# A change to a kernel

A Trainium2 kernel in Tile. Each change is traced through the code before it is run; then its result is given, and at the end why.

## The inputs

From the reference program:

~~~python
D_MODEL = 1024
BATCH = 1
SEQ = 256
DEPTH = 2
GRID_W = 64
NA_HEADS = 8
NA_HEAD_DIM = 64
NA_WIN_R = 8
NA_WIN_C = 16
NA_W = NA_HEADS * NA_HEAD_DIM
MLA_HEADS = 4
MLA_Q_RANK = 384
MLA_KV_RANK = 256
MLA_NOPE = 128
MLA_ROPE = 64
MLA_V = 128
MLA_QK = MLA_NOPE + MLA_ROPE
MLA_W = MLA_HEADS * MLA_V
GQA_HEADS = 8
GQA_KV_HEADS = 2
GQA_HEAD_DIM = 64
GQA_WINDOW = 128
GQA_Q_W = GQA_HEADS * GQA_HEAD_DIM
GQA_KV_W = GQA_KV_HEADS * GQA_HEAD_DIM
BLOCK = 128
N_BRANCH = 3
D_FF = 2816
CONV_W = 3
ROPE_THETA = 10000.0
EPS = 1e-6
NEG_INF = -1e30
IN_SPLITS = (3 * NA_W, MLA_Q_RANK, MLA_KV_RANK, MLA_ROPE, GQA_Q_W, 2 * GQA_KV_W, N_BRANCH * D_MODEL)
IN_W = 3 * NA_W + MLA_Q_RANK + MLA_KV_RANK + MLA_ROPE + GQA_Q_W + 2 * GQA_KV_W + N_BRANCH * D_MODEL
DEEPNORM_ALPHA = (2 * DEPTH) ** 0.25
DEEPNORM_BETA = (8 * DEPTH) ** -0.25
LN_EPS = 1e-5
ROPE_THETA_2 = 500000.0
ROPE_FRACTION = 4
RWKV_HEAD_DIM = 64
RWKV_DIM = D_MODEL // 2
RWKV_HEADS = RWKV_DIM // RWKV_HEAD_DIM
def setup_inputs(seed=0):
    out = dict(first_inputs(seed))
    for name, value in second_inputs(seed + 1).items():
        if name != "x":
            out[name + "_2"] = value
    return out
def setup_inputs(seed=0):
    import zlib
    import numpy as np
    out = dict(_drawn_inputs(seed))
    spreads = {}
    factors = {'b_gate': 8.0,
     'na_rpb': 3.345,
     'mla_qa_g': 8.0,
     'mla_kva_g': 6.646,
     'gqa_sink': 8.0,
     'ab_w_up_2': 8.0,
     'ab_a0_2': 8.0,
     'ab_k_k_2': 59.435,
     'ab_k_a_2': 23.604,
     'ab_lnx_g_2': 28.43,
     'ab_lnx_b_2': 26.437}
    for name, (base, spread) in spreads.items():
        noise = np.random.default_rng([zlib.crc32(name.encode()), seed]).standard_normal(out[name].shape)
        drawn = base * np.exp(spread * noise) if base else spread * noise
        out[name] = __import__('jax').numpy.asarray(drawn.astype(out[name].dtype))
    for name, factor in factors.items():
        out[name] = (out[name] * factor).astype(out[name].dtype)
    return out
~~~

## The kernel

This version passes the check below. Parts that the changes do not touch are left out, as marked.

~~~python
import math
from contextlib import ExitStack
import numpy as np
import concourse.bass as bass
import concourse.tile as tile
from concourse import mybir
from concourse._compat import with_exitstack
F32 = mybir.dt.float32
F32R = mybir.dt.float32r
AF = mybir.ActivationFunctionType
OP = mybir.AluOpType
AX = mybir.AxisListType
PSUM = bass.MemoryType.PSUM
P = 128
T = 256
D = 1024
KT = D // P
# ... lines 18 to 24 left out
C_GQ, C_GKV, C_GATE = 2240, 2752, 3008
R_COLS = 1824
def _layout(parts):
    at, out = 0, {}
    for name, width in parts:
        out[name] = (at, width)
        at += width
# ... lines 32 to 39 stand in the diff
def _const_a():
    a = np.zeros((P, CA_W), np.float32)
    def put(name, x):
        at, w = CA[name]
        a[:x.shape[0], at:at + w] = x.reshape(x.shape[0], w)
    put("ident", np.eye(P, dtype=np.float32))
    f = np.float32
    inv = (f(1.0) / (f(10000.0) ** (np.arange(0, 64, 2, dtype=f) / f(64)))).astype(f)
    ang = np.arange(T, dtype=f)[:, None] * inv[None, :]
    cos, sin = np.cos(ang).astype(f).T, np.sin(ang).astype(f).T
    put("cos", np.concatenate([cos] * 4))
    put("sin", np.concatenate([-sin, sin] * 2))
    col = np.arange(64)[::-1]
    start = np.clip(col - 8, 0, 48)
    key = np.arange(64)[None, :]
    ok = (key >= start[:, None]) & (key < start[:, None] + 16)
    put("colmask", np.concatenate([np.where(ok, 0.0, NEG).astype(f)] * 2))
    i = np.arange(P)[:, None, None] + 128 * np.arange(2)[None, :, None]
    j = np.arange(T)[None, None, :]
    put("band", np.where(np.abs(i - j) <= 128, 0.0, NEG).astype(f))
    return a
def _const_b():
    a = np.zeros((P, CB_W), np.float32)
    f = np.float32
    def put(name, x):
        at, w = CB[name]
        a[:x.shape[0], at:at + w] = np.asarray(x, f).reshape(x.shape[0], w)
    def both(fn):
        q0 = np.arange(P)[:, None]
        m = [fn(q0, np.arange(P)[None, :]), fn(q0 + P, np.arange(T)[None, :])]
        return np.where(np.concatenate(m, 1), 0.0, NEG).astype(f)
    put("causal", both(lambda i, j: j <= i))
    put("dil", np.concatenate([
# ... lines 73 to 76 left out
    s = np.arange(P)[:, None]
    t = np.arange(P)[None, :]
    put("tri", (s <= t) & (s // 64 == t // 64))
    put("bones", s // 64 == t // 64)
    u = np.arange(64)
# ... lines 82 to 95 stand in the diff
    cos, sin = np.cos(ang).astype(f).T, np.sin(ang).astype(f).T
    put("cos2", np.concatenate([cos, cos]))
    put("sin2", np.concatenate([-sin, sin]))
    return a
def _f(ap):
    return ap.bitcast(F32)
class Core:
    def __init__(self, ctx, tc):
        self.tc, self.nc = tc, tc.nc
        e = ctx.enter_context
        self.cst = e(tc.tile_pool(name="cst", bufs=1))
        self.wp = e(tc.tile_pool(name="wp", bufs=3))
        self.act = e(tc.tile_pool(name="act", bufs=1))
        self.ps = e(tc.tile_pool(name="ps", bufs=1, space=PSUM))
        self.n_w = 0
    def lin(self, shape=(P, 2, T)):
        return self.ps.tile(list(shape), F32, name="lin", tag="lin", bufs=3)
    def bank(self, tag, shape, bufs=2):
        return self.ps.tile(list(shape), F32, name=tag, tag=tag, bufs=bufs)
    def weights(self, kt, cols, srcs):
        nc = self.nc
        raw = self.wp.tile([P, kt, cols], F32, name="raw", tag="raw", bufs=2)
        hi = self.wp.tile([P, kt, cols], F32R, name="whi", tag="whi", bufs=2)
        lo = self.wp.tile([P, kt, cols], F32R, name="wlo", tag="wlo", bufs=2)
        for dst, src in srcs:
            nc.sync.dma_start(dst(raw), src)
        nc.scalar.copy(hi, raw)
        c = int(kt * self.pool_share)
        if c:
            nc.gpsimd.tensor_tensor(lo[:, :c], raw[:, :c], _f(hi[:, :c]), op=OP.subtract)
        nc.vector.tensor_tensor(lo[:, c:], raw[:, c:], _f(hi[:, c:]), op=OP.subtract)
        return hi, lo
    pool_share = 0.25
    def wcols(self, w, k0, kt, c0, cols):
        src = w[k0 * P:(k0 + kt) * P, c0:c0 + cols].rearrange("(k p) n -> p k n", p=P)
        return self.weights(kt, cols, [(lambda r: r, src)])
    def mm3(self, out, w, x, ws, xs, first=True, last=True, w_moves=False):
# ... lines 133 to 149 left out
    def split(self, hi, lo, src):
        self.nc.scalar.copy(hi, src)
        self.nc.vector.tensor_tensor(lo, src, _f(hi), op=OP.subtract)
    def split_scaled(self, hi, lo, src, scale):
        nc = self.nc
        nc.scalar.activation(hi, src, AF.Copy, scale=scale)
        nc.vector.scalar_tensor_tensor(lo, src, scale, _f(hi), op0=OP.mult, op1=OP.subtract)
    def token_sums(self, tiles, w=1, sel=None):
        nc = self.nc
        p = self.bank("tr", (P, 2, w))
        sel = self.ones[:, 0:w] if sel is None else sel
# ... lines 161 to 164 left out
    def rsqrt(self, sums, n, eps, w=1):
        nc = self.nc
        v = self.act.tile([P, 2, w], F32, name="var", tag="var", bufs=4)
        r = self.act.tile([P, 2, w], F32, name="rnat", tag="rnat", bufs=4)
        nc.vector.tensor_scalar(v, sums, 1.0 / n, eps, op0=OP.mult, op1=OP.add)
        nc.gpsimd.tensor_tensor(r, v, self.mhalf[:, None, 0:w].to_broadcast([P, 2, w]), op=OP.pow)
        return r
# ... lines 172 to 181 left out
def back(ap):
    dims = [list(d) for d in ap.ap]
    step, n = dims[-1]
# ... lines 185 to 199 left out
        self.k.nc.vector.tensor_reduce(s, self.p, axis=AX.X, op=OP.add)
        return s
class Rms:
    def __init__(self, k, x, g):
        self.k, self.x, self.g = k, x, g
        self.hi = k.act.tile([P, KT, T], F32R, name="hh", tag="hh")
        self.lo = k.act.tile([P, KT, T], F32R, name="hl", tag="hl")
        self.sums = Sums(k, 1)
    def feed(self, j):
# ... lines 209 to 211 left out
        sq = k.act.tile([P, 2, T], F32, name="sq", tag="sq", bufs=2)
# ... lines 213 to 236 left out
        o = k.act.tile([P, D], F32, name="on", tag=("hh", "hl")[t])
# ... lines 238 to 244 left out
def columns(k, rows, name):
# ... lines 246 to 250 left out
    out, at = [], 0
# ... lines 252 to 262 left out
class First:
# ... lines 264 to 283 left out
    def evac(self, dst, ps, r, n=2, scale=None):
# ... lines 285 to 289 left out
    def transposed(self, p_, rev=False):
        k, nc = self.k, self.k.nc
        tr = k.bank("tr", (P, 2, 2, P))
# ... lines 293 to 301 left out
    def finish(self, y, wbr_rows=None):
        k, nc = self.k, self.k.nc
        yh = self.mp.tile([P, 4, T], F32R, name="yh", tag="yh", bufs=2)
        yl = self.mp.tile([P, 4, T], F32R, name="yl", tag="yl", bufs=2)
        for qt in range(2):
            tr = k.bank("tr", (P, 4, P))
# ... lines 308 to 332 left out
    def small_rms(self, c, n, w):
        k, nc = self.k, self.k.nc
        sq = self.big((n, T), "csq")
# ... lines 336 to 338 left out
    def mixer(self, l, x, rms, then=None):
        k, nc, a, d = self.k, self.k.nc, self.a, self.cols[l]
        w_in = a["w_in"][l]
        with k.tc.tile_pool(name=f"mix{l}", bufs=1) as mp:
# ... lines 343 to 351 left out
            for i in range(3):
# ... lines 353 to 355 left out
                else:
                    def src(c, n):
# ... lines 358 to 379 left out
            rk, rkn = self.small_rms(ct[:, 3:5, :], 2, 256)
# ... lines 381 to 487 left out
            for j in range(2):
# ... lines 489 to 492 left out
                for t in range(2):
                    nc.scalar.activation(vn[:, t, 4 * j:4 * j + 4, :64],
                                         ps[:, t, :].rearrange("p (h d) -> p h d", d=64), AF.Copy,
                                         scale=rn[:, t, :])
            y = mp.tile([P, 2, 512], F32, name="y_nat", tag="y_nat", bufs=1)
            for kv in range(2):
# ... lines 499 to 502 left out
                for j in range(4):
# ... lines 504 to 513 left out
                    for qt in range(2):
                        nc.scalar.activation(pr[:, qt, :], pr[:, qt, :], AF.Exp, bias=nm[:, qt, j:j + 1],
                                             scale=-1.0)
# ... lines 517 to 534 left out
            for hg in range(2):
                nab = big((4, 6, 64), "nab")
                for odd in range(2):
                    for j in range(4):
                        src = bass.AP(tensor=rpb.tensor,
# ... lines 540 to 546 left out
            for hg in range(2):
                pvs = None
                for j in range(4):
# ... lines 550 to 557 left out
                    for qt in range(2):
                        bias = nabs[hg][:, j, 2 * qt:2 * qt + 4, :].rearrange("p r c -> p (r c)")
                        nc.vector.tensor_tensor_reduce(pr[:, qt, :], s[:, qt, :], bias, -1.0, 1e38,
                                                       OP.add, OP.min, nm[:, qt:qt + 1])
                    for qt in range(2):
                        nc.scalar.activation(pr[:, qt, :], pr[:, qt, :], AF.Exp, bias=nm[:, qt:qt + 1],
                                             scale=-1.0)
# ... lines 565 to 578 left out
            for j in range(4):
# ... lines 580 to 583 left out
                xs = x[:, 2 * j:2 * j + 2, :]
# ... lines 585 to 588 left out
        k, nc, a, d, mp = self.k, self.k.nc, self.a, self.cols[l], self.mp
# ... lines 590 to 623 left out
    def ffn(self, l, x, rms, next_g):
# ... lines 625 to 629 left out
        with k.tc.tile_pool(name=f"ffn{l}", bufs=1) as fp:
# ... lines 631 to 636 left out
            for j in range(NF // 2):
                cs = []
                for s in range(2):
# ... lines 640 to 648 left out
                    for f in range(2):
                        i = s * NF + 2 * j + f
                        nc.scalar.activation(c[:, f, :], u[:, f, 1:T + 1], AF.Identity,
                                             bias=d["conv_b"][:, i:i + 1], scale=d["w1"][:, i:i + 1])
# ... lines 653 to 677 left out
def setup(k, a):
# ... lines 679 to 683 left out
    k.ident, k.cos, k.sin, k.colmask, k.band = (get(n) for n in ("ident", "cos", "sin", "colmask", "band"))
    k.ones = k.cst.tile([P, P], F32, name="ones")
    nc.gpsimd.memset(k.ones, 1.0)
    k.mhalf = k.cst.tile([P, 8], F32, name="mhalf")
    nc.gpsimd.memset(k.mhalf, -0.5)
class Norm:
# ... lines 690 to 692 left out
    def feed(self, j, parts):
        k, nc, x = self.k, self.k.nc, self.x
        xs = x[:, 2 * j:2 * j + 2, :]
# ... lines 696 to 709 left out
        sq = k.act.tile([P, 2, T], F32, name="lsq", tag="sq", bufs=2)
# ... lines 711 to 713 left out
    def end(self):
        k, nc, x = self.k, self.k.nc, self.x
        hi = k.act.tile([P, KT, T], F32R, name="hh", tag="hh")
        lo = k.act.tile([P, KT, T], F32R, name="hl", tag="hl")
# ... lines 718 to 720 left out
        sq = k.act.tile([P, 2, 1], F32, name="mu2", tag="var", bufs=4)
        rn = k.act.tile([P, 2, 1], F32, name="rn", tag="rnat", bufs=4)
        nc.vector.tensor_scalar(mv, s, 1.0 / D, None, op0=OP.mult)
        nc.vector.tensor_tensor(sq, mu, mu, op=OP.mult)
# ... lines 725 to 728 left out
        for j in range(4):
            xs = x[:, 2 * j:2 * j + 2, :]
# ... lines 731 to 734 left out
            for t in (2 * j, 2 * j + 1):
                nc.scalar.activation(hi[:, t, :], x[:, t, :], AF.Identity, bias=self.b[:, t:t + 1],
                                     scale=self.g[:, t:t + 1])
# ... lines 738 to 741 left out
class Second:
    def __init__(self, k, a):
# ... lines 744 to 760 left out
        ika = k.cst.tile([P, 4], F32, name="ika")
        nc.vector.tensor_scalar(ika, self.c["ka"], -1.0, 1.0, op0=OP.mult, op1=OP.add)
# ... lines 763 to 768 left out
    def rotary(self, x, n):
# ... lines 770 to 774 left out
        nc.gpsimd.tensor_tensor(x, x, bc(self.b["cos2"][0:32], n), op=OP.mult)
        nc.gpsimd.tensor_tensor(sw, sw, bc(self.b["sin2"][0:32], n), op=OP.mult)
        nc.vector.tensor_tensor(x, x, sw, op=OP.add)
    def causal_pv(self, p, pv, v, tag="tr"):
        k, nc = self.k, self.k.nc
        tr = k.bank(tag, (P, 3, P), 3 if tag == "lin" else 2)
        for i in range(3):
            nc.tensor.transpose(tr[:, i, :], p[:, i * P:(i + 1) * P], k.ident)
        pt = self.mp.tile([P, 3, P], F32, name="pT", tag="pT", bufs=2)
        nc.scalar.copy(pt, tr)
# ... lines 785 to 787 left out
    def normalise(self, y, pv):
        nc, n = self.k.nc, y.shape[1]
        rec = self.mp.tile([P, n], F32, name="rec", tag="rec", bufs=4)
        nc.vector.reciprocal(rec, pv[:, :, 128])
        nc.vector.tensor_tensor(y, pv[:, :, :128], rec[:, :, None].to_broadcast([P, n, 128]), op=OP.mult)
    def to_feat(self, y, yh, yl, n, tag="tr"):
        k, nc = self.k, self.k.nc
        for qt in range(2):
            tr = k.bank(tag, (P, n, P), 3 if tag == "lin" else 2)
            for f in range(n):
                nc.tensor.transpose(tr[:, f, :], y[:, qt, f, :], k.ident)
            k.split(yh[:, :, qt * P:(qt + 1) * P], yl[:, :, qt * P:(qt + 1) * P], tr)
    def rwkv_moba(self, x, rms, w_out_done):
        k, nc, a, c, b = self.k, self.k.nc, self.a, self.c, self.b
        mp = self.mp
        self.rot_bufs = 1
        w_in = a["ab_w_in_2"][0]
# ... lines 805 to 811 stand in the diff
        nc.sync.dma_start(wup[64:65, :], a["ab_w0_2"][0:1, :])
        nc.sync.dma_start(aup[64:128, :], a["ab_a_up_2"][0])
# ... lines 814 to 820 stand in the diff
        def project(c0, cols, dsts):
            w = k.wcols(w_in, 0, KT, c0, cols)
            ps = k.lin()
            for f, (dst, m, mix, om) in enumerate(dsts):
                k.feat(ps[0:m, f, :], w, f * P, h, m=m)
            if st["r"] is None:
                st["r"] = rms.end()
            r = st["r"]
            z = zs[st["n"] % 2]
            st["n"] += 1
            m = dsts[0][1]
            n = len(dsts)
            nc.vector.tensor_tensor(z[0:m, 0:n, 1:T + 1], ps[0:m, 0:n, :], bc(r[0:m, :], n), op=OP.mult)
# ... lines 834 to 840 stand in the diff
        project(1792, 32, [(zl[0:32, 2, :], 32, col(c["mix2"], 0, 32), col(om, 14, 32))])
        rkv = [r4(n) for n in ("r4_", "k4", "v4")]
        for q in (1, 0, 2):
            for j in range(2):
# ... lines 845 to 851 stand in the diff
        for t in range(2):
            p = k.bank("sc", (P, 512))
            nc.tensor.matmul(p, tw[0:65, t * P:(t + 1) * P], wup[0:65, :], start=True, stop=True)
            nc.scalar.activation(sg[:, t, :], p, AF.Sigmoid)
        A = r4("a4")
        for j in range(2):
            p = k.bank("sc", (P, 2, T))
            for f in range(2):
                i = 2 * j + f
                nc.tensor.matmul(p[:, f, :], aup[64:128, i * P:(i + 1) * P], zl[64:128, 0, :], start=True, stop=True)
            for f in range(2):
                i = 2 * j + f
                nc.scalar.activation(A[:, i, :], p[:, f, :], AF.Sigmoid, bias=c["a0"][:, i:i + 1])
        nc.scalar.activation(zl[:, 1, :], zl[:, 1, :], AF.Sigmoid)
        nc.scalar.activation(zl[0:32, 2, :], zl[0:32, 2, :], AF.Sigmoid)
        pp = r4("pp", (4, 4, 65))
        nc.gpsimd.memset(pp[:, :, :, 0:1], 1.0)
        pi = r4("pi")
        for j in range(2):
            p = k.bank("tr", (P, 2, T))
            for f in range(2):
                i = 2 * j + f
                for t in range(2):
                    nc.tensor.matmul(p[:, f, t * P:(t + 1) * P], sg[:, t, i * P:(i + 1) * P], b["tri"],
                                     start=True, stop=True)
            pc = p.rearrange("p f (c t) -> p f c t", t=64)
            nc.scalar.activation(pp[:, 2 * j:2 * j + 2, :, 1:65], pc, AF.Exp, scale=-DECAY)
            nc.scalar.activation(pi[:, 2 * j:2 * j + 2, :], p, AF.Exp, scale=DECAY)
        ch = lambda t: t.rearrange("p f (c t) -> p f c t", t=64)
        sel = b["bones"][:, 0:128:64]
        def head_rows(n, tag="tr"):
            e = r4("ne", (2, 8, 64))
            nc.scalar.copy(e[:, 0], n[:, 0, :, None].to_broadcast([P, 8, 64]))
            nc.vector.tensor_copy(e[:, 1], n[:, 1, :, None].to_broadcast([P, 8, 64]))
            e = e.rearrange("p t h d -> p t (h d)")
            for j in range(2):
                p = k.bank(tag, (P, 2, T))
                for f in range(2):
                    i = 2 * j + f
                    for t in range(2):
                        nc.tensor.transpose(p[:, f, t * P:(t + 1) * P],
                                            e[:, t, i * P:(i + 1) * P], ident)
                yield j, p
        def head_sums(x4):
            p = k.bank("tr", (P, 2, 8))
            for t in range(2):
                for i in range(4):
                    nc.tensor.matmul(p[:, t, 2 * i:2 * i + 2], x4[:, i, t * P:(t + 1) * P], sel, start=True, stop=True)
            return p
        KK = r4("kk")
        for i in range(4):
            nc.gpsimd.tensor_scalar(KK[:, i, :], K[:, i, :], c["kk"][:, i:i + 1], 0.0, op0=OP.mult, op1=OP.add)
        sq = r4("kksq")
        nc.scalar.activation(sq, KK, AF.Square)
        p = head_sums(sq)
        n1 = mp.tile([P, 2, 8], F32, name="n1")
        n2 = mp.tile([P, 2, 8], F32, name="n2")
        nc.vector.tensor_scalar(n1, p, 1e-24, None, op0=OP.max)
# ... lines 910 to 1048 stand in the diff
            for j in range(2):
                w = k.wcols(w_in, 0, KT, R_COLS + q * 512 + j * 256, 256)
                ps = k.lin()
                for f in range(2):
                    k.feat(ps[:, f, :], w, f * P, h)
# ... lines 1054 to 1056 left out
            qk.append(z)
        vb = r4("vb", (2, 4, 129))
        nc.gpsimd.memset(vb[:, :, :, 128:129], 1.0)
        for j in range(2):
            w = k.wcols(w_in, 0, KT, R_COLS + 1024 + j * 256, 256)
            ps = k.lin()
            for t in range(2):
                k.tok(ps[:, t, :], w, 0, 256, h, t)
# ... lines 1065 to 1070 stand in the diff
            pvs = [k.bank("pv", (P, 2, 129), 1), k.bank("lin", (P, 2, 129), 3)]
            for hh in range(2):
                hd = 2 * hp + hh
                q, kx = qk[0][:, hd, :], qk[1][:, hd, :]
                s = k.bank("lin", (P, 384), 3)
# ... lines 1076 to 1079 left out
                for qt, sl in ((0, slice(0, 128)), (1, slice(128, 384))):
                    nc.vector.tensor_tensor_reduce(pr[:, sl], s[:, sl], b["causal"][:, sl], -sc_, 1e38,
                                                   OP.add, OP.min, nm[:, qt:qt + 1])
                for qt, sl in ((0, slice(0, 128)), (1, slice(128, 384))):
                    nc.scalar.activation(pr[:, sl], pr[:, sl], AF.Exp, bias=nm[:, qt:qt + 1], scale=-1.0)
# ... lines 1085 to 1110 stand in the diff
        k, nc = self.k, self.k.nc
        for j in range(4):
            w = k.wcols(w_out, 0, KT, j * 256, 256)
            ps = k.lin()
# ... lines 1115 to 1117 left out
    def dilated(self, x, h, norm):
        k, nc, a, b, mp = self.k, self.k.nc, self.a, self.b, self.mp
        w_in = a["c_w_in_2"][0]
        self.rot_bufs = 3
        yh = mp.tile([P, 8, T], F32R, name="yh")
        yl = mp.tile([P, 8, T], F32R, name="yl")
        sc_ = 128.0 ** -0.5
        for hp in range(4):
            qs = mp.tile([P, 4, 2, T], F32, name="qs", tag="qs", bufs=2)
            for g in range(4):
                w = k.wcols(w_in, 0, KT, g * 1024 + hp * 256, 256)
# ... lines 1129 to 1131 left out
                nc.scalar.copy(qs[:, g], ps)
# ... lines 1133 to 1135 left out
            w = k.wcols(w_in, 0, KT, 4096 + hp * 256, 256)
# ... lines 1137 to 1139 left out
            nc.scalar.copy(vb[:, :, :, :128], ps.rearrange("p t (h d) -> p t h d", d=128))
            y = mp.tile([P, 2, 2, 128], F32, name="y", tag="y", bufs=2)
            pvs = [k.bank("pv", (P, 2, 129), 1), k.bank("lin", (P, 2, 129), 3)]
            for hh in range(2):
# ... lines 1144 to 1164 left out
    def mlp(self, l, x, h, norm):
        k, nc, a = self.k, self.k.nc, self.a
        w1, w2 = a["mlp_w1_2"][l], a["mlp_w2_2"][l]
        with k.tc.tile_pool(name=f"mlp{l}", bufs=1) as mp:
# ... lines 1169 to 1183 left out
        with k.tc.tile_pool(name="rwkv", bufs=1) as self.mp:
# ... lines 1185 to 1199 left out
def tile_kernel(ctx, tc, a, out):
# ... lines 1201 to 1214 left out
    rms = f.ffn(1, x, rms, s.c["final"])
# ... lines 1216 to 1222 left out
def kernel(**inputs):
    import concourse.bacc as _bacc
    import concourse.tile as _tile
    from concourse.bass_utils import run_bass_kernel_spmd as _run
    nc = _bacc.Bacc("TRN2", target_bir_lowering=False, num_devices=1)
    arrays = {f"in_{n}": np.ascontiguousarray(inputs[n]) for n in _INS}
    arrays["in_const_a"] = _const_a()
    arrays["in_const_b"] = _const_b()
# ... lines 1231 to 1237 stand in the diff
~~~

## The check

Each version is built for the chip and then run in the instruction-level simulator with its race detector on. The run must end, and the outputs must be finite and agree with the reference within bounds. A version can fail by a data race, a semaphore race, a deadlock, NaN or inf, wrong values, a read of memory that it has not written, or a refusal by the build. The simulator fills memory that was never written with NaN and refuses most reads of bytes that still belong to an earlier tile. Tile gives a tile its slot at its first write; tiles of one tag take their slots in the order in which the code first writes them, while other ready work may be reordered; a deadlock over slots is found when the kernel is built.

## Change 1, to the kernel above

~~~diff
--- before.py
+++ after.py
@@ -32,8 +32,8 @@
     return out, at
 CA, CA_W = _layout([("ident", 128), ("cos", 256), ("sin", 256), ("colmask", 64), ("band", 512)])
 CB, CB_W = _layout([
-    ("causal", 384), ("tri", 128), ("bones", 128), ("lmask", 128),
-    ("xmask", 5 * 64), ("m1", 64), ("m1t", 64), ("eye", 64), ("cos2", 256), ("sin2", 256),
+    ("causal", 384), ("tri", 128), ("bones", 128), ("strict", 128), ("incl", 64),
+    ("levels", 3 * 128), ("near", 64), ("eye8", 8), ("ones8", 128), ("cos2", 256), ("sin2", 256),
     ("dil", 3 * 384),
 ])
 CB_RWKV, CB_DIL = CB["dil"][0], CB["cos2"][0]
@@ -82,14 +82,16 @@
     strict = u[:, None] < u[None, :]
     incl = u[:, None] <= u[None, :]
     two = lambda m: np.concatenate([m, m], 0)
-    put("lmask", two(np.concatenate([strict, incl], 1)))
+    put("strict", -np.kron(np.eye(2), strict))
+    put("incl", two(incl))
     def level(b):
         r, c = u[:, None], u[None, :]
         return (r // (2 * b) == c // (2 * b)) & (r % (2 * b) >= b) & (c % (2 * b) < b)
-    put("xmask", two(np.concatenate([level(b) for b in (2, 4, 8, 16, 32)], 1)))
-    put("m1", two(level(1)))
-    put("m1t", two(level(1).T))
-    put("eye", two(np.eye(64)))
+    put("levels", np.concatenate([np.kron(np.eye(2), level(b) + np.eye(64)) for b in (8, 16, 32)], 1))
+    at = u[:, None] // 8 == u[None, :] // 8
+    put("near", -two(strict & at).astype(f))
+    put("eye8", np.arange(P)[:, None] % 8 == np.arange(8)[None, :])
+    put("ones8", s // 8 == t // 8)
     half = 16
     inv = (f(500000.0) ** (-np.arange(half, dtype=f) / f(half))).astype(f)
     ang = np.arange(T, dtype=f)[:, None] * inv[None, :]
@@ -805,7 +807,7 @@
         h = (rms.hi, rms.lo)
         ident = k.ident
         def r4(name, shape=(4, T), dt=F32):
-            return mp.tile([P] + list(shape), dt, name=name, tag="r4", bufs=14)
+            return mp.tile([P] + list(shape), dt, name=name, tag="r4", bufs=12)
         wa = r4("wa", (2, 512))
         wup, aup = wa[:, 0, :], wa[:, 1, :]
         nc.sync.dma_start(wup[0:64, :], a["ab_w_up_2"][0])
@@ -814,7 +816,7 @@
         gup = r4("gup", (2, 512))
         nc.sync.dma_start(gup[:, 0, :], a["ab_g_up_2"][0, 0:128, :])
         nc.sync.dma_start(gup[0:32, 1, :], a["ab_g_up_2"][0, 128:160, :])
-        zs = [mp.tile([P, 2, T + 1], F32, name=f"z{i}") for i in range(2)]
+        zs = [mp.tile([P, 2, T + 1], F32, name=f"z{i}", tag="z", bufs=2) for i in range(2)]
         for z in zs:
             nc.gpsimd.memset(z[:, :, 0:1], 0.0)
         st = {"n": 0, "r": None}
@@ -834,7 +836,7 @@
             for f, (dst, m, mix, om) in enumerate(dsts):
                 nc.scalar.activation(dst, z[0:m, f, 1:T + 1], AF.Copy, scale=om)
                 nc.vector.scalar_tensor_tensor(dst, z[0:m, f, 0:T], mix, dst, op0=OP.mult, op1=OP.add)
-        zl = r4("zl", (3, T))
+        zl = r4("zl")
         col = lambda t, i, m=P: t[0:m, i:i + 1]
         mix, om = c["mix"], c["om"]
         project(1536, 256, [(zl[:, 0, :], P, col(mix, 12), col(om, 12)), (zl[:, 1, :], P, col(mix, 13), col(om, 13))])
@@ -845,7 +847,7 @@
                 i = 4 * q + 2 * j
                 project(i * P, 256, [(rkv[q][:, 2 * j + f, :], P, col(mix, i + f), col(om, i + f)) for f in range(2)])
         R, K, V = rkv
-        tw = mp.tile([P, T], F32, name="tw")
+        tw = zl[:, 3, :]
         nc.gpsimd.memset(tw[64:65, :], 1.0)
         nc.scalar.activation(tw[0:64, :], zl[0:64, 0, :], AF.Tanh)
         sg = r4("sg", (2, 512))
@@ -910,139 +912,77 @@
         nc.gpsimd.tensor_tensor(n2, n1, k.mhalf[:, None, :].to_broadcast([P, 2, 8]), op=OP.pow)
         for j, p in head_rows(n2):
             nc.vector.tensor_tensor(KK[:, 2 * j:2 * j + 2, :], KK[:, 2 * j:2 * j + 2, :], p, op=OP.mult)
-        AR = mp.tile([P, 4, 4, 2, 64], F32, name="ar")
-        nc.vector.scalar_tensor_tensor(AR[:, :, :, 0, :], ch(KK), -1.0, pp[:, :, :, 0:64], op0=OP.mult, op1=OP.mult)
-        B = r4("b4")
-        nc.gpsimd.tensor_tensor(B, A, pi, op=OP.mult)
-        nc.vector.tensor_tensor(B, B, KK, op=OP.mult)
-        nc.gpsimd.tensor_tensor(AR[:, :, :, 1, :], ch(R), pp[:, :, :, 1:65], op=OP.mult)
-        for i in range(4):
-            nc.gpsimd.tensor_scalar(A[:, i, :], A[:, i, :], c["ka"][:, i:i + 1], c["ika"][:, i:i + 1],
-                                    op0=OP.mult, op1=OP.add)
-        nc.vector.tensor_tensor(K, K, A, op=OP.mult)
-        KT_ = r4("kt4")
-        nc.vector.tensor_tensor(KT_, K, pi, op=OP.mult)
-        def natural(x4, name):
-            n = r4(name, (4, 4, 64))
-            for t in range(2):
+        halves = [(slice(hf * 64, hf * 64 + 64),) * 2 for hf in range(2)]
+        def r8(name):
+            return mp.tile([P, 4, 4, 128], F32, name=name, tag="r8", bufs=6)
+        def pair(out, w, v):
+            for rw, hc in halves:
+                nc.tensor.matmul(out[rw], w[:, hc], v, start=True, stop=True)
+        AR = mp.tile([P, 4, 4, 2, 64], F32, name="ar", tag="r8", bufs=6)
+        AQ, RQ = AR[:, :, :, 0, :], AR[:, :, :, 1, :]
+        nc.vector.tensor_tensor(AQ, ch(KK), pp[:, :, :, 0:64], op=OP.mult)
+        AP_ = r4("ap")
+        nc.gpsimd.tensor_tensor(AP_, A, pi, op=OP.mult)
+        def off_zero(t):
+            for rw, hc in halves:
+                nc.gpsimd.memset(t[rw, :, :, 64 - hc.start:128 - hc.start], 0.0)
+            return t
+        Bb = off_zero(r8("bb"))
+        for rw, hc in halves:
+            nc.vector.tensor_tensor(Bb[rw, :, :, hc], ch(AP_)[rw], ch(KK)[rw], op=OP.mult)
+        nc.gpsimd.tensor_tensor(RQ, ch(R), pp[:, :, :, 1:65], op=OP.mult)
+        def natural(x8, name):
+            n = r8(name)
+            for i in range(4):
                 p = k.bank("tr", (P, 4, P))
+                for cc in range(4):
+                    nc.tensor.transpose(p[:, cc, :], x8[:, i, cc, :], ident)
+                (nc.scalar.copy if i % 2 else nc.vector.tensor_copy)(n[:, i], p)
+            return n
+        strict = b["strict"].rearrange("p (h s) -> p h s", s=64)
+        m64 = lambda m, n: m[:, None, :].to_broadcast([P, n, 64])
+        def scores(x8, name, also=None):
+            l0, l1 = r8(name), r4(name + "1", (4, 4, 64))
+            ps = []
+            for cc in range(4):
+                p = k.bank(("sc", "tr")[cc % 2], (P, 4, 128))
                 for i in range(4):
-                    nc.tensor.transpose(p[:, i, :], x4[:, i, t * P:(t + 1) * P], ident)
-                for c2 in range(2):
-                    for hf in range(2):
-                        (nc.scalar.copy if hf else nc.vector.tensor_copy)(
-                            n[hf * 64:hf * 64 + 64, 2 * t + c2, :, :],
-                            p[c2 * 64:c2 * 64 + 64, :, hf * 64:hf * 64 + 64])
-            return n
-        Vn, Bn, Kn = natural(V, "vn4"), natural(B, "bn4"), natural(KT_, "kn4")
-        G = r4("g4")
+                    nc.tensor.matmul(p[:, i, :], x8[:, i, cc, :], AR[:, i, cc], start=True, stop=True)
+                if also:
+                    also(cc, p[:, :, 0:64])
+                ps.append(p)
+            for cc, p in enumerate(ps):
+                nc.vector.tensor_tensor(l0[:, cc].rearrange("p f (h s) -> p f h s", s=64),
+                                        p[:, :, None, 0:64].to_broadcast([P, 4, 2, 64]),
+                                        strict[:, None].to_broadcast([P, 4, 2, 64]), op=OP.mult)
+                nc.vector.tensor_tensor(l1[:, cc], p[:, :, 64:128], m64(b["incl"], 4), op=OP.mult)
+            return l0, l1
+        near = r4("near", (4, 4, 64))
+        small = mp.tile([P, 16, 8], F32, name="small")
+        def pick(cc, p):
+            nc.vector.tensor_tensor(near[:, cc], p, m64(b["near"], 4), op=OP.mult)
+            nc.vector.tensor_reduce(small[:, 4 * cc:4 * cc + 4], near[:, cc].rearrange("p f (b t) -> p f t b", t=8),
+                                    axis=AX.X, op=OP.add)
+        LB0, LB1 = scores(Bb, "lb", pick)
+        wide = r4("wide", (16, 8, 8))
+        nc.gpsimd.tensor_tensor(wide, small[:, :, :, None].to_broadcast([P, 16, 8, 8]),
+                                b["eye8"][:, None, None, :].to_broadcast([P, 16, 8, 8]), op=OP.mult)
+        coef = r4("coef", (16, 8, 8))
         for j in range(2):
-            p = k.bank("sc", (P, 2, T))
-            for f in range(2):
-                i = 2 * j + f
-                nc.tensor.matmul(p[:, f, :], gup[:, 0, i * P:(i + 1) * P], zl[:, 1, :], start=True, stop=False)
-                nc.tensor.matmul(p[:, f, :], gup[0:32, 1, i * P:(i + 1) * P], zl[0:32, 2, :], start=False, stop=True)
-            nc.scalar.copy(G[:, 2 * j:2 * j + 2, :], p)
-        for i in range(4):
-            nc.vector.scalar_tensor_tensor(R[:, i, :], R[:, i, :], c["rk"][:, i:i + 1], K[:, i, :],
-                                           op0=OP.mult, op1=OP.mult)
-        for j in range(2):
-            p = k.bank("sc", (P, 2, T))
-            for f in range(2):
-                nc.tensor.matmul(p[:, f, :], b["bones"], R[:, 2 * j + f, :], start=True, stop=True)
-            t = slice(2 * j, 2 * j + 2)
-            nc.vector.tensor_tensor(V[:, t, :], V[:, t, :], p, op=OP.mult)
-        units = [(i, slice(hf * 64, hf * 64 + 64)) for i in range(4) for hf in range(2)]
-        LB = mp.tile([P, 4, 4, 128], F32, name="lb")
-        LK = mp.tile([P, 4, 4, 128], F32, name="lk")
-        Tm = r4("tm", (4, 4, 64))
-        Tt = r4("tt", (4, 4, 64))
-        lmask = b["lmask"][:, None, :].to_broadcast([P, 4, 128])
-        m64 = lambda m, n: m[:, None, :].to_broadcast([P, n, 64])
-        for cc in range(4):
-            t64 = slice(cc * 64, cc * 64 + 64)
-            p = k.bank("sc", (P, 4, 128))
-            for i, rw in units:
-                nc.tensor.matmul(p[rw, i, :], B[rw, i, t64], AR[rw, i, cc, :, :], start=True, stop=True)
-            nc.vector.tensor_tensor(LB[:, cc], p, lmask, op=OP.mult)
-            p = k.bank("tr", (P, 4, 64))
-            for i, rw in units:
-                nc.tensor.matmul(p[rw, i, :], AR[rw, i, cc, 0, :], B[rw, i, t64], start=True, stop=True)
-            nc.vector.tensor_tensor(Tm[:, cc], p, m64(b["m1"], 4), op=OP.mult)
-            nc.vector.tensor_tensor(Tt[:, cc], LB[:, cc, :, 0:64], m64(b["m1t"], 4), op=OP.mult)
-            nc.gpsimd.tensor_tensor(Tm[:, cc], Tm[:, cc], m64(b["eye"], 4), op=OP.add)
-            nc.gpsimd.tensor_tensor(Tt[:, cc], Tt[:, cc], m64(b["eye"], 4), op=OP.add)
-        for cc in range(4):
-            t64 = slice(cc * 64, cc * 64 + 64)
-            p = k.bank("sc", (P, 4, 128))
-            for i, rw in units:
-                nc.tensor.matmul(p[rw, i, :], KT_[rw, i, t64], AR[rw, i, cc, :, :], start=True, stop=True)
-            nc.vector.tensor_tensor(LK[:, cc], p, lmask, op=OP.mult)
-        X = r4("xm", (4, 4, 64))
-        for lv in range(5):
-            for hv in range(2):
-                cs = slice(2 * hv, 2 * hv + 2)
-                flat = lambda t: t[:, cs].rearrange("p c f s -> p (c f) s")
-                p = k.bank("sc", (P, 2, 4, 64))
-                for c2 in range(2):
-                    for i, rw in units:
-                        nc.tensor.matmul(p[rw, c2, i, :], LB[rw, 2 * hv + c2, i, 0:64], Tm[rw, 2 * hv + c2, i, :],
-                                         start=True, stop=True)
-                nc.vector.tensor_tensor(flat(X), p.rearrange("p c f s -> p (c f) s"),
-                                        m64(b["xmask"][:, lv * 64:(lv + 1) * 64], 8), op=OP.mult)
-                if lv < 4:
-                    p = k.bank("tr", (P, 2, 4, 64))
-                    for c2 in range(2):
-                        for i, rw in units:
-                            nc.tensor.matmul(p[rw, c2, i, :], Tt[rw, 2 * hv + c2, i, :], X[rw, 2 * hv + c2, i, :],
-                                             start=True, stop=True)
-                    nc.vector.tensor_tensor(flat(Tm), flat(Tm), p.rearrange("p c f s -> p (c f) s"), op=OP.add)
-                p = k.bank("sc", (P, 2, 4, 64))
-                for c2 in range(2):
-                    for i, rw in units:
-                        nc.tensor.matmul(p[rw, c2, i, :], X[rw, 2 * hv + c2, i, :], Tt[rw, 2 * hv + c2, i, :],
-                                         start=True, stop=True)
-                nc.vector.tensor_tensor(flat(Tt), flat(Tt), p.rearrange("p c f s -> p (c f) s"), op=OP.add)
-        Y = r4("y4")
-        S = None
-        for cc in range(4):
-            t64 = slice(cc * 64, cc * 64 + 64)
-            p = k.bank("sc", (P, 4, 64))
-            for i, rw in units:
-                nc.tensor.matmul(p[rw, i, :], LK[rw, cc, i, 0:64], Vn[rw, cc, i, :], start=True, stop=S is None)
-                if S is not None:
-                    nc.tensor.matmul(p[rw, i, :], AR[rw, i, cc, 0, :], S[rw, i, :], start=False, stop=True)
-            xs = mp.tile([P, 4, 64], F32, name="xs", tag="xs", bufs=2)
-            nc.scalar.copy(xs, p)
-            p = k.bank("sc", (P, 4, 64))
-            for i, rw in units:
-                nc.tensor.matmul(p[rw, i, :], Tt[rw, cc, i, :], xs[rw, i, :], start=True, stop=True)
-            u = mp.tile([P, 4, 64], F32, name="u_", tag="u_", bufs=2)
-            nc.vector.tensor_copy(u, p)
-            if cc < 3:
-                p = k.bank("tr", (P, 4, 64))
-                for i, rw in units:
-                    nc.tensor.matmul(p[rw, i, :], Bn[rw, cc, i, :], u[rw, i, :], start=True, stop=False)
-                    nc.tensor.matmul(p[rw, i, :], Kn[rw, cc, i, :], Vn[rw, cc, i, :], start=False, stop=True)
-                s2 = mp.tile([P, 4, 64], F32, name="s_", tag="s_", bufs=2)
-                last = pp[:, :, cc, 64:65].to_broadcast([P, 4, 64])
-                if S is None:
-                    nc.vector.tensor_tensor(s2, p, last, op=OP.mult)
-                else:
-                    nc.vector.tensor_tensor(s2, p, S, op=OP.add)
-                    nc.vector.tensor_tensor(s2, s2, last, op=OP.mult)
-            p = k.bank("tr", (P, 4, 64))
-            for i, rw in units:
-                if S is not None:
-                    nc.tensor.matmul(p[rw, i, :], S[rw, i, :], AR[rw, i, cc, 1, :], start=True, stop=False)
-                nc.tensor.matmul(p[rw, i, :], u[rw, i, :], LB[rw, cc, i, 64:128], start=S is None, stop=False)
-                nc.tensor.matmul(p[rw, i, :], Vn[rw, cc, i, :], LK[rw, cc, i, 64:128], start=False, stop=True)
-            nc.scalar.copy(Y[:, :, t64], p)
-            if cc < 3:
-                S = s2
+            p = k.bank("tr", (P, 8, 8, 8))
+            nc.tensor.matmul(p.rearrange("p u t s -> p (u t s)"), b["ones8"],
+                             wide[:, 8 * j:8 * j + 8].rearrange("p u t s -> p (u t s)"), start=True, stop=True)
+            nc.scalar.copy(coef[:, 8 * j:8 * j + 8], p)
+        inv8 = mp.tile([P, 16, 8], F32, name="inv8")
+        terms = r4("terms", (8, 16, 8))
+        nc.vector.tensor_copy(inv8[:, :, 0], b["eye8"][:, 0:1].to_broadcast([P, 16]))
+        for t in range(1, 8):
+            nc.vector.tensor_copy(terms[:, t, :, t], b["eye8"][:, t:t + 1].to_broadcast([P, 16]))
+        for t in range(1, 8):
+            nc.vector.tensor_tensor(terms[:, t, :, 0:t], coef[:, :, t, 0:t], inv8[:, :, 0:t], op=OP.mult)
+            nc.vector.tensor_reduce(inv8[:, :, t], terms[:, t, :, 0:t + 1], axis=AX.X, op=OP.add)
+        nc.gpsimd.tensor_tensor(LB0, LB0, ident[:, None, None, :].to_broadcast([P, 4, 4, P]), op=OP.add)
         r = st["r"]
-        for t in range(KT):
-            nc.vector.scalar_tensor_tensor(x[:, t, :], x[:, t, :], c["final"][:, t:t + 1], r, op0=OP.mult, op1=OP.mult)
         qk = []
         for q in range(2):
             z = r4("mq")
@@ -1065,6 +1005,57 @@
             for t in range(2):
                 nc.scalar.activation(vb[:, t, 2 * j:2 * j + 2, :128], ps[:, t, :].rearrange("p (h d) -> p h d", d=128),
                                      AF.Copy, scale=rms.rn[:, t, :])
+        X0, S0, Y = r4("x0", (4, 4, 64)), r4("s0", (4, 4, 64)), r4("y4")
+        Tm, Z = r8("tm"), r8("zm")
+        Tb = k.act.tile([P, 4, 4, 128], F32, name="tb", tag="hl")
+        def by_chunk(tag, w, v):
+            p = k.bank(tag, (P, 4, 128))
+            for i in range(4):
+                nc.tensor.matmul(p[:, i, :], w[:, i, :], v[:, i, :], start=True, stop=True)
+            return p
+        def begin(cc):
+            blocks = lambda t: t.rearrange("p f (b t) -> p f b t", t=8)
+            nc.vector.tensor_tensor(
+                blocks(Tb[:, cc]), inv8[:, 4 * cc:4 * cc + 4, None, :].to_broadcast([P, 4, 16, 8]),
+                b["ones8"].rearrange("p (b t) -> p b t", t=8)[:, None].to_broadcast([P, 4, 16, 8]), op=OP.mult)
+            p = k.bank("tr", (P, 4, 128))
+            for i in range(4):
+                nc.tensor.transpose(p[:, i, :], Tb[:, cc, i, :], ident)
+            nc.scalar.copy(Tm[:, cc], p)
+        def step(lv, cc):
+            p = by_chunk("sc", LB0[:, cc], Tm[:, cc])
+            nc.vector.tensor_tensor(Z[:, cc], p, b["levels"][:, None, lv * 128:(lv + 1) * 128].to_broadcast([P, 4, 128]),
+                                    op=OP.mult)
+            if lv < 2:
+                p = by_chunk("tr", Tb[:, cc], Z[:, cc])
+                nc.scalar.copy(Tm[:, cc], p)
+            p = by_chunk("sc", Z[:, cc], Tb[:, cc])
+            (nc.vector.tensor_copy if cc % 2 else nc.scalar.copy)(Tb[:, cc], p)
+        def values(hv):
+            cs = slice(2 * hv, 2 * hv + 2)
+            for dst, at in ((X0, lambda i, cc: LK0[:, cc, i, :]), (S0, lambda i, cc: Kn[:, i, cc, :])):
+                p = k.bank("tr", (P, 2, 4, 64))
+                for c2 in range(2):
+                    for i in range(4):
+                        pair(p[:, c2, i, :], at(i, 2 * hv + c2), Vn[:, 2 * hv + c2, i, :])
+                nc.scalar.copy(dst[:, cs], p)
+            p = k.bank("tr", (P, 4, 2, 64))
+            for c2 in range(2):
+                for i in range(4):
+                    pair(p[:, i, c2, :], Vb[:, 2 * hv + c2, i, :], LK1[:, 2 * hv + c2, i, :])
+            nc.scalar.copy(ch(Y)[:, :, cs], p)
+        for cc in range(4):
+            begin(cc)
+        for cc in range(4):
+            step(0, cc)
+        Bn = natural(Bb, "bn8")
+        for i in range(4):
+            nc.gpsimd.tensor_scalar(A[:, i, :], A[:, i, :], c["ka"][:, i:i + 1], c["ika"][:, i:i + 1],
+                                    op0=OP.mult, op1=OP.add)
+        nc.vector.tensor_tensor(K, K, A, op=OP.mult)
+        Kb = off_zero(r8("kb"))
+        for rw, hc in halves:
+            nc.vector.tensor_tensor(Kb[rw, :, :, hc], ch(K)[rw], ch(pi)[rw], op=OP.mult)
         y = r4("yb", (2, 4, 128))
         sc_ = 128.0 ** -0.5
         for hp in range(2):
@@ -1085,26 +1076,125 @@
                 self.causal_pv(pr, [pvs[qt][:, hh, :] for qt in range(2)], lambda kt: vb[:, kt, hd, :], "lin")
             for qt in range(2):
                 self.normalise(y[:, qt, 2 * hp:2 * hp + 2, :], pvs[qt])
-        p = head_sums(Y)
-        m1 = mp.tile([P, 2, 8], F32, name="m1")
-        nc.vector.tensor_scalar(m1, p, 1.0 / 64, None, op0=OP.mult)
-        for j, p in head_rows(m1):
+        for cc in range(4):
+            step(1, cc)
+        LK0, LK1 = scores(Kb, "lk")
+        Kn = natural(Kb, "kn8")
+        for cc in range(4):
+            step(2, cc)
+        Vn, Vb = r4("vn4", (4, 4, 64)), off_zero(r8("vb8"))
+        for t in range(2):
+            p = k.bank("tr", (P, 4, P))
+            for i in range(4):
+                nc.tensor.transpose(p[:, i, :], V[:, i, t * P:(t + 1) * P], ident)
+            for c2 in range(2):
+                for rw, hc in halves:
+                    src = p[c2 * 64:c2 * 64 + 64, :, hc]
+                    nc.vector.tensor_copy(Vn[rw, 2 * t + c2], src)
+                    nc.scalar.copy(Vb[rw, 2 * t + c2, :, hc], src)
+        values(0)
+        values(1)
+        G = r4("g4")
+        for j in range(2):
+            p = k.bank("sc", (P, 2, T))
+            for f in range(2):
+                i = 2 * j + f
+                nc.tensor.matmul(p[:, f, :], gup[:, 0, i * P:(i + 1) * P], zl[:, 1, :], start=True, stop=False)
+                nc.tensor.matmul(p[:, f, :], gup[0:32, 1, i * P:(i + 1) * P], zl[0:32, 2, :], start=False, stop=True)
+            nc.scalar.copy(G[:, 2 * j:2 * j + 2, :], p)
+        for i in range(4):
+            nc.vector.scalar_tensor_tensor(R[:, i, :], R[:, i, :], c["rk"][:, i:i + 1], K[:, i, :],
+                                           op0=OP.mult, op1=OP.mult)
+        for j in range(2):
+            p = k.bank("sc", (P, 2, T))
+            for f in range(2):
+                nc.tensor.matmul(p[:, f, :], b["bones"], R[:, 2 * j + f, :], start=True, stop=True)
             t = slice(2 * j, 2 * j + 2)
-            nc.vector.tensor_tensor(Y[:, t, :], Y[:, t, :], p, op=OP.subtract)
-        sq = r4("ysq")
-        nc.scalar.activation(sq, Y, AF.Square)
-        r8 = k.rsqrt(head_sums(sq), 64, 64e-5, 8)
+            nc.vector.tensor_tensor(V[:, t, :], V[:, t, :], p, op=OP.mult)
+        last = lambda rw, n: pp[rw, :, 0:3, 64:65].to_broadcast([n, 4, 3, 64])
+        Ab = off_zero(r8("ab8"))
+        for rw, hc in halves:
+            nc.vector.tensor_tensor(Ab[rw, :, 1:4, hc], AQ[rw, :, 1:4, :], last(rw, 64), op=OP.mult)
+        nc.gpsimd.tensor_tensor(RQ[:, :, 1:4, :], RQ[:, :, 1:4, :], last(slice(0, P), P), op=OP.mult)
+        ub = mp.tile([P, 4, 128], F32, name="ub", tag="z", bufs=2)
+        sb = mp.tile([P, 4, 128], F32, name="sb", tag="z", bufs=2)
+        for t in (ub, sb):
+            nc.gpsimd.memset(t, 0.0)
+        def scan(cc, S):
+            xs, y = X0[:, cc], ch(Y)[:, :, cc, :]
+            if S is not None:
+                p = k.bank("sc", (P, 4, 64))
+                for i in range(4):
+                    pair(p[:, i, :], Ab[:, i, cc, :], S[:, i, :])
+                nc.vector.tensor_tensor(xs, xs, p, op=OP.subtract)
+            p = k.bank("sc", (P, 4, 64))
+            for i in range(4):
+                pair(p[:, i, :], Tb[:, cc, i, :], xs[:, i, :])
+            u = mp.tile([P, 4, 64], F32, name="u_", tag="u_", bufs=1)
+            nc.vector.tensor_copy(u, p)
+            for rw, hc in halves:
+                nc.scalar.copy(ub[rw, :, hc], p[rw])
+            if S is not None:
+                p = k.bank("tr", (P, 4, 64))
+                for i in range(4):
+                    pair(p[:, i, :], sb[:, i, :], RQ[:, i, cc, :])
+                nc.vector.tensor_tensor(y, y, p, op=OP.add)
+            nS = None
+            if cc < 3:
+                if S is not None:
+                    nc.gpsimd.tensor_tensor(S, S, pp[:, :, cc - 1, 64:65].to_broadcast([P, 4, 64]), op=OP.mult)
+                    nc.gpsimd.tensor_tensor(S0[:, cc], S0[:, cc], S, op=OP.add)
+                p = k.bank("sc", (P, 4, 64))
+                for i in range(4):
+                    pair(p[:, i, :], Bn[:, i, cc, :], u[:, i, :])
+                nS = S0[:, cc]
+                nc.vector.tensor_tensor(nS, nS, p, op=OP.add)
+                for rw, hc in halves:
+                    nc.scalar.copy(sb[rw, :, hc], nS[rw])
+            p = k.bank("tr", (P, 4, 64))
+            for i in range(4):
+                pair(p[:, i, :], ub[:, i, :], LB1[:, cc, i, :])
+            nc.vector.tensor_tensor(y, y, p, op=OP.add)
+            return nS
+        ysq = r4("ysq")
+        def head_norm(t):
+            tt = slice(t * P, (t + 1) * P)
+            y = Y[:, :, tt]
+            p = k.bank("tr", (P, 4, P))
+            nc.tensor.matmul(p, b["bones"], y, start=True, stop=True)
+            nc.vector.scalar_tensor_tensor(y, p, -1.0 / 64, y, op0=OP.mult, op1=OP.add)
+            nc.scalar.activation(ysq[:, :, tt], y, AF.Square)
+            p = k.bank("tr", (P, 8))
+            for i in range(4):
+                nc.tensor.matmul(p[:, 2 * i:2 * i + 2], ysq[:, i, tt], sel, start=True, stop=True)
+            v = mp.tile([P, 8], F32, name="yv", tag="yv", bufs=2)
+            nc.vector.tensor_scalar(v, p, 1.0 / 64, 64e-5, op0=OP.mult, op1=OP.add)
+            nc.gpsimd.tensor_tensor(v, v, k.mhalf, op=OP.pow)
+            e = r4("ye", (8, 64))
+            nc.scalar.copy(e, v[:, :, None].to_broadcast([P, 8, 64]))
+            e = e.rearrange("p h d -> p (h d)")
+            p = k.bank("tr", (P, 4, P))
+            for i in range(4):
+                nc.tensor.transpose(p[:, i, :], e[:, i * P:(i + 1) * P], ident)
+            nc.vector.tensor_tensor(y, y, p, op=OP.mult)
+            for i in range(4):
+                nc.scalar.activation(Y[:, i, tt], Y[:, i, tt], AF.Identity, bias=c["lb"][:, i:i + 1],
+                                     scale=c["lg"][:, i:i + 1])
+            nc.vector.tensor_tensor(y, y, V[:, :, tt], op=OP.add)
+            nc.vector.tensor_tensor(y, y, G[:, :, tt], op=OP.mult)
+        S = None
+        for cc in range(4):
+            S = scan(cc, S)
+            if cc == 1:
+                head_norm(0)
+        head_norm(1)
+        for t in range(KT):
+            nc.vector.scalar_tensor_tensor(x[:, t, :], x[:, t, :], c["final"][:, t:t + 1], r, op0=OP.mult, op1=OP.mult)
         yh = k.act.tile([P, KT, T], F32R, name="yh", tag="hh")
         yl = k.act.tile([P, KT, T], F32R, name="yl", tag="hl")
-        for j, p in head_rows(r8):
-            t = slice(2 * j, 2 * j + 2)
-            nc.vector.tensor_tensor(Y[:, t, :], Y[:, t, :], p, op=OP.mult)
-            for i in (2 * j, 2 * j + 1):
-                nc.scalar.activation(Y[:, i, :], Y[:, i, :], AF.Identity, bias=c["lb"][:, i:i + 1],
-                                     scale=c["lg"][:, i:i + 1])
-            nc.vector.tensor_tensor(Y[:, t, :], Y[:, t, :], V[:, t, :], op=OP.add)
-            nc.vector.tensor_tensor(Y[:, t, :], Y[:, t, :], G[:, t, :], op=OP.mult)
-            k.split(yh[:, t, :], yl[:, t, :], Y[:, t, :])
+        for t in range(2):
+            tt = slice(t * P, (t + 1) * P)
+            k.split(yh[:, 0:4, tt], yl[:, 0:4, tt], Y[:, :, tt])
         self.to_feat(y, yh[:, 4:8, :], yl[:, 4:8, :], 4, "lin")
         self.out_proj(x, a["ab_w_out_2"][0], (yh, yl), w_out_done)
     def out_proj(self, x, w_out, y, norm):
@@ -1231,7 +1321,7 @@
     a = {n[3:]: nc.dram_tensor(n, v.shape, mybir.dt.from_np(v.dtype), kind="ExternalInput").ap()
          for n, v in arrays.items()}
     out = nc.dram_tensor("out_0", (1, T, D), F32, kind="ExternalOutput").ap()
-    with _tile.TileContext(nc) as tc:
+    with _tile.TileContext(nc, schedule_with_timeline_sim=True) as tc:
         tile_kernel(tc, a, out)
     r = _run(nc, [arrays], core_ids=[0])
     return r.results[0]["out_0"]
~~~

### Trace

1. The hunks, in order.
   - `_layout`/`_const_b`: new constants `strict`, `incl`, `levels`, `near`, `eye8`, `ones8` replace `lmask`, `xmask`, `m1`, `m1t`, `eye`.
   - `r4` goes from `bufs=14` to `bufs=12`.
   - `zs` gets tag `z` with 2 slots, later reused by `ub` and `sb`.
   - `zl` takes the full `(4, T)`, and `tw` becomes `zl[:, 3, :]`.
   - The RWKV body is rewritten. There is a new tag `r8` (`[P,4,4,128]`, 6 slots), `scores`, an 8x8 block inverse, and PSUM tags `sc`/`tr`.
   - The `mq`/`vb` projections now run before the rest of the scan preparation.
   - New `begin`, `step` and `values`, with `Tb` in `k.act` tag `hl`; `step(0)`, `Bn` and `Kb` come before MoBA.
   - After MoBA: `step(1)`, `scores(Kb)`, `Kn`, `step(2)`, `Vn/Vb`, `values`, `G`, the bonus, `Ab`, `scan`, `head_norm`.
   - `TileContext` takes `schedule_with_timeline_sim=True`.

2. Constants. The declared widths are `strict` 128, `incl` 64, `levels` 384, `near` 64, `eye8` 8, `ones8` 128. `np.kron(np.eye(2), strict)` is 128x128, `two(incl)` is 128x64, and three 128-wide krons make 384. `s // 8 == t // 8` is 128x128. The old block held 640 columns and the new one 776, so 544 bytes more per partition. `CB["dil"]` and `CB["cos2"]` are still looked up by name. The shapes agree.

3. `tw`. `project(1792, ...)` writes `zl[0:32, 2, :]`, and plane 3 is otherwise unused. `memset(tw[64:65])` and the Tanh into `tw[0:64]` write all 65 rows that `tw[0:65, ...]` reads. Closed.

4. Tag `z`. `ub` and `sb` are first written after `scan` preparation, when both `zs` tiles have had their last `project`. `nc.gpsimd.memset(t, 0.0)` covers the whole of each before `pair` reads it. Closed.

5. Operands in the new body. `pair` does `nc.tensor.matmul(out[rw], w[:, hc], v)`: K=128, M=64, output at partition 0 or 64, a column-tile position the Trainium skill's TensorE page allows. GpSimd operands (`wide`, `LB0 += ident`, `S`, `S0`, `RQ`) are all SBUF. Each PSUM tile of `[P,4,128]` fp32 is 2 KiB, one bank. Each Vector op on PSUM has one PSUM input. `natural` reads a `Bb` that is whole: `off_zero` zeroes the off blocks and the multiplies fill the others.

6. The small inverse. `terms[:, t, :, t]` is written for t=1..7. At t=1 `terms[..., 0:1]` is written from `coef[..., 0:1]` and `inv8[..., 0:1]`, and the reduce takes 0:2. At t=7 columns 0:7 are written and 0:8 reduced. No unwritten column is read. `coef` is filled for j=0,1, 8 units each, from `wide`. Closed.

7. `hl`. The last reads of `rms.lo` are in the `vb` projections. `Tb` is first written in `begin`, after them in code. `yl` follows in the same tag, after the last scan read of `Tb`. Size is 8 KiB in both cases. No cycle there.

8. Tag `r8`, 6 slots, in order of first write: `ar`, `bb`, `lb`, `tm`, `zm`, `bn8`, `kb`, `lk`, `kn8`, `vb8`, `ab8`.
   - The first six take slots 1 to 6.
   - `kb` is seventh. `bb` is last read by `natural(Bb, "bn8")`, so its slot goes to `kb`.
   - `lk` is eighth. Who has left by then? `ar` is read later by `RQ[:, i, cc, :]` in `scan`. `lb` is read by `by_chunk("sc", LB0[:, cc], Tm[:, cc])` up to `step(2, cc)`. `tm` is read by that same line. `zm` is written and read in `step(2)`. `bn8` is read by `Bn[:, i, cc, :]` in `scan`. `kb` is read by this very `scores` and by `natural(Kb)`.
   - Six live tiles fill six slots. `lk` can get a slot only when `step(2)` has finished with `lb`, `tm` or `zm`.

9. Question: can `step(2)` run ahead of the writes to `lk`? It stands later in code but reads nothing of `lk`, so only PSUM order matters.
   - In `scores(Kb, "lk")` the loop `k.bank(("sc", "tr")[cc % 2], ...)` takes `sc`, `tr`, `sc`, `tr` for cc=0..3. `bank` defaults to `bufs=2`, so both `sc` and both `tr` slots are taken.
   - Each is released only after `l0[:, cc]` and `l1[:, cc]` are computed from it. The `l0` write is the first write of `lk`, which has no slot.
   - `step(2, 0)` begins with `p = by_chunk("sc", ...)`. That `sc` tile is first written after the two `sc` tiles of `scores`, because tiles of one tag go in code order. It waits for an `sc` slot.
   - So `lk` waits for `step(2)`, `step(2)` waits for `sc`, and `sc` waits for `lk`. Reordering does not help, since no scheduled order may place `step(2)`'s `sc` tile before those of `scores`.

10. The first call, `scores(Bb, "lb", pick)`, as a comparison: `lb` is the third `r8` tile, with free slots, so the four banks drain. `pick` needs only `near` and `small`. That call closes.

11. Tag `r4`, 12 slots, checked at `values(0)`. Still to be read are `gup` and `zl` (for `G`), `K` and `R` (for the bonus), `V`, `pp`, `lb1`, `yb`, `lk1` and `vn4`: ten tiles. `x0` and `s0` make twelve. `y4`, first written by `nc.scalar.copy(ch(Y)[:, :, cs], p)`, is the thirteenth.
   - `lk1` is read again by `values(1)`, and `vn4` likewise. `gup` and `zl` wait for both `G` matmul pairs, which need only `sc`; these can run early.
   - After those matmuls `gup` is released, and its slot can serve `y4`. A correction to the first suspicion therefore applies: with `sc` free, `y4` does get a slot. Then `g4` takes that of `zl`. The tag is tight but not shown to be stuck.

12. Earlier `r4` points. At MoBA: `gup`, `zl`, `K`, `R`, `V`, `pp`, `lb1`, two `mq`, `vb`, `yb` are eleven, since `A` and `pi` are released by the `K` multiply and the `Kb` multiplies. That fits 12.

13. Space: `r8` adds 48 KiB, while `lb`, `lk`, `ar`, two `r4` slots, and the `xs`/`s_` pairs go. The total cannot be formed, because the `cst`, `act` and `wp` tiles are partly left out.

14. Weighing. No illegal operand or unwritten read was found. The slot cycle of steps 8 and 9 holds on every schedule: six live `r8` tiles, and the two `sc` banks held by `scores` ahead of `step(2)`. The forecast is that the build reports a deadlock at the first write of `lk`. What could spare it is only a space refusal met earlier, which the printed lines do not show.

Verdict before the run: it deadlocks (chance of passing: 6 in 100).

### Result

The version deadlocked.

~~~text
DeadlockException: Deadlock detected!
Tile whi_12205 (needed by I-12208, InstTensorCopy from kernel.py::124) is waiting for a slot of tag 'whi' (without tag= or offset=, a tile's tag is its name) of pool 'wp' (bufs=2); all of that tag's slots are held by whi_12051, whi_12138.
Tile raw_12398 (needed by I-12401, InstDMACopy from kernel.py::123) is waiting for a slot of tag 'raw' (without tag= or offset=, a tile's tag is its name) of pool 'wp' (bufs=2); all of that tag's slots are held by raw_12204, raw_12271.
Tile yl_12031 (needed by I-12042, InstTensorTensor from kernel.py::154) is waiting for a slot of tag 'hl' of pool 'act' (bufs=1); all of that tag's slots are held by tb_11204.
Tile lk_11501 (needed by I-11523, InstTensorTensor from kernel.py::955) is waiting for a slot of tag 'r8' of pool 'rwkv' (bufs=6); all of that tag's slots are held by ar_10743, bn8_11305, kb_11335, lb_10755, tm_11202, zm_11203.
Tile tr_11532 (needed by I-11533, InstMatmult from kernel.py::939) is waiting for a slot of tag 'tr' (without tag= or offset=, a tile's tag is its name) of pool 'ps' (bufs=2); all of that tag's slots are held by tr_11508, tr_11518.
Tile sc_11556 (needed by I-11557, InstMatmult from kernel.py::1014) is waiting for a slot of tag 'sc' (without tag= or offset=, a tile's tag is its name) of pool 'ps' (bufs=2); all of that tag's slots are held by sc_11503, sc_11513.
If the tiles on a line above must be live at the same time, raise bufs= for their tag or give some of them another tag.
  line 1324, in kernel: with _tile.TileContext(nc, schedule_with_timeline_sim=True) as tc:
~~~

## Trying a fix

Steps 8 and 9 found it: lk_11501 waits for r8, whose six slots include lb_10755, tm_11202 and zm_11203; sc_11556 of step(2) waits behind sc_11503 and sc_11513, held for lk's masks. A repair must put step(2) before scores(Kb, "lk").

~~~diff
--- before.py
+++ after.py
@@ -1079,8 +1079,8 @@
         for cc in range(4):
             step(1, cc)
+        for cc in range(4):
+            step(2, cc)
         LK0, LK1 = scores(Kb, "lk")
         Kn = natural(Kb, "kn8")
-        for cc in range(4):
-            step(2, cc)
         Vn, Vb = r4("vn4", (4, 4, 64)), off_zero(r8("vb8"))
         for t in range(2):
~~~

step(2) reads only lb, tm, zm, Tb and constants, so it can finish first and free three r8 slots for lk, kn8 and vb8; ab8 can take kb's slot. The r4 count reaches thirteen at y4, but the last reads of K need no new tile, and those of gup and zl need only sc. The remaining risk is a numeric or race fault that the deadlock hid. Chance of passing: 79 in 100.

The patched version passed the check.

The pass confirms that, once `step(2)` stood ahead of `scores(Kb, "lk")`, no slot wait stayed closed, and that the space total and the values hold; the patched version was not run on a chip. The patch cures the fault by order alone and keeps 6 slots for `r8` and 12 for `r4`. It gives up placing the `sc` tiles of those scores ahead of those of `step(2)`. The try's "must" was too strong: the message also names a larger `bufs=` or another tag, and either could open the wait at `lk` if the space allows.

## Why change 1 failed

The rule is stated with the check: a slot is given at first write, and tiles of one tag are first written in code order. Work that is to free a slot therefore cannot take a PSUM bank ahead of an earlier tile of that bank's tag. Before the change `LB` and `LK` each had a tag of their own, so no bank of scores waited for a slot that later work held.

On a chip. The build stops while the instructions are being ordered, so no program exists and nothing reaches a chip.

The trace in hindsight. The forecast of a deadlock at the first write of `lk` was right. Steps 8 and 9 decided it, and the message prints the six holders of step 8 by name. The trace did not spell out the wait of the `tr` tile, which is that of `natural(Kb, "kn8")`: line 939 is the transpose in `natural`, and both `tr` slots are held by the scores. The tight `r4` tag of steps 11 and 12 is settled by the patched version, which keeps 12 slots there. The space sum that step 13 left open, because it rested on left-out lines, is settled by the same pass.

To carry over. When a rewrite puts many large tiles under one tag, list the live tiles at each first write. If the tag is full, check whether the work that would free a slot needs a slot of any tag, in PSUM or SBUF, that stays held until the waiting write is done.
